# Expert 0's gather and gate projection in halves, with an earlier refill of its ring slot and merged semaphores

A Trainium2 kernel in raw Bass, reviewed for correctness before it was run.

## The reference

~~~python
import jax, jax.numpy as jnp
from jax import lax
import numpy as np
D_MODEL = 1024
BATCH = 1
SEQ = 256
DEPTH = 2
N_GMLP_GROUPS = 8
GMLP_GROUP_DIM = 64
GMLP_WIDTH = N_GMLP_GROUPS * GMLP_GROUP_DIM
CHUNK = 128
N_SB_HEADS = 8
SB_HEAD_DIM = 64
SB_WIDTH = N_SB_HEADS * SB_HEAD_DIM
SB_BLOCK = 128
EVEN_IN_WIDTH = 2 * GMLP_WIDTH + 3 * SB_WIDTH
EVEN_MIX_WIDTH = GMLP_WIDTH + SB_WIDTH
CONV_WIDTH = D_MODEL
CONV_K = 3
N_GROUPS = 4
EXPERTS_PER_GROUP = 8
N_EXPERTS = N_GROUPS * EXPERTS_PER_GROUP
EXPERT_TOP_K = 2
EXPERT_FF = 512
EPS = 1e-6
N_EVEN = (DEPTH + 1) // 2
N_ODD = DEPTH // 2
kernel_name = "hybrid_gmlp_stickbreak_shortconv_hmoe"
def rms_norm(x, gain):
    xf = x.astype(jnp.float32)
    y = xf * lax.rsqrt(jnp.mean(xf * xf, axis=-1, keepdims=True) + EPS)
    return (y * gain.astype(jnp.float32)).astype(x.dtype)
def chunked_spatial_gating(u, v, w_s, b_s, v_gain):
    b, s, g, d = v.shape
    v = rms_norm(v, v_gain)
    causal = jnp.tril(jnp.ones((CHUNK, CHUNK), dtype=bool))
    w = jnp.where(causal[None], w_s, jnp.zeros_like(w_s)).astype(v.dtype)
    vc = v.reshape(b, s // CHUNK, CHUNK, g, d)
    mixed = jnp.einsum('gts,bnsgd->bntgd', w, vc) + b_s.T.astype(v.dtype)[None, None, :, :, None]
    return u * mixed.reshape(b, s, g, d)
def stick_breaking_attention(q, k, v):
    b, s, h, d = q.shape
    nb = s // SB_BLOCK
    scale = d ** -0.5
    qb = q.reshape(b, nb, SB_BLOCK, h, d).transpose(1, 0, 2, 3, 4)
    kpos = jnp.arange(s)
    def block(args):
        qi, i = args
        z = jnp.einsum('bthd,bshd->bhts', qi, k).astype(jnp.float32) * scale
        qpos = i * SB_BLOCK + jnp.arange(SB_BLOCK)
        causal = kpos[None, :] < qpos[:, None]
        log_beta = jax.nn.log_sigmoid(z)
        log_keep = jnp.where(causal, jax.nn.log_sigmoid(-z), 0.0)
        suffix = lax.cumsum(log_keep, axis=3, reverse=True) - log_keep
        a = jnp.where(causal, jnp.exp(log_beta + suffix), 0.0)
        return jnp.einsum('bhts,bshd->bthd', a.astype(v.dtype), v)
    out = lax.map(block, (qb, jnp.arange(nb)))
    return out.transpose(1, 0, 2, 3, 4).reshape(b, s, h, d)
def short_conv_mixer(p, conv_w):
    gate_b, gate_c, h = jnp.split(p, 3, axis=-1)
    y = gate_c * h
    conv = lax.conv_general_dilated(
        y, conv_w.astype(y.dtype)[:, None, :],
        window_strides=(1,), padding=[(CONV_K - 1, 0)],
        dimension_numbers=('NWC', 'WIO', 'NWC'),
        feature_group_count=CONV_WIDTH)
    return gate_b * conv
def hierarchical_moe(x, w_router_group, w_router_expert, w_gate, w_up, w_down):
    b, s, d = x.shape
    t = x.reshape(-1, d)
    group_prob = jax.nn.softmax((t @ w_router_group).astype(jnp.float32), axis=-1)
    top_gp, top_g = lax.top_k(group_prob, 1)
    top_gp, top_g = top_gp[:, 0], top_g[:, 0]
    expert_logits = jnp.einsum('td,gde->tge', t, w_router_expert).astype(jnp.float32)
    sel_logits = jnp.take_along_axis(expert_logits, top_g[:, None, None], axis=1)[:, 0]
    top_el, top_e = lax.top_k(sel_logits, EXPERT_TOP_K)
    top_ep = jax.nn.softmax(top_el, axis=-1)
    expert_idx = top_g[:, None] * EXPERTS_PER_GROUP + top_e
    weights = top_gp[:, None] * top_ep
    combine = jnp.sum(jax.nn.one_hot(expert_idx, N_EXPERTS, dtype=jnp.float32) * weights[..., None], axis=1)
    combine = combine.astype(t.dtype)
    out = jnp.zeros_like(t)
    for e in range(N_EXPERTS):
        h = jax.nn.silu(t @ w_gate[e]) * (t @ w_up[e])
        out = out + combine[:, e:e + 1] * (h @ w_down[e])
    return out.reshape(b, s, d)
def setup_inputs(seed: int = 0) -> dict:
    key = jax.random.key(seed)
    ks = jax.random.split(key, 18)
    f32 = jnp.float32
    nrm = lambda k, shape, scale: jax.random.normal(k, shape, f32) * scale
    return {
        "x": jax.random.normal(ks[0], (BATCH, SEQ, D_MODEL), f32),
        "even_w_in": nrm(ks[1], (N_EVEN, D_MODEL, EVEN_IN_WIDTH), D_MODEL ** -0.5),
        "even_w_out": nrm(ks[2], (N_EVEN, EVEN_MIX_WIDTH, D_MODEL), EVEN_MIX_WIDTH ** -0.5),
        "gmlp_w_s": nrm(ks[3], (N_EVEN, N_GMLP_GROUPS, CHUNK, CHUNK), CHUNK ** -0.5),
        "gmlp_b_s": 1.0 + nrm(ks[4], (N_EVEN, N_GMLP_GROUPS, CHUNK), 0.1),
        "gmlp_v_gain": 1.0 + nrm(ks[5], (N_EVEN, N_GMLP_GROUPS, GMLP_GROUP_DIM), 0.05),
        "odd_w_in": nrm(ks[6], (N_ODD, D_MODEL, 3 * CONV_WIDTH), D_MODEL ** -0.5),
        "odd_conv_w": nrm(ks[7], (N_ODD, CONV_K, CONV_WIDTH), CONV_K ** -0.5),
        "odd_w_out": nrm(ks[8], (N_ODD, CONV_WIDTH, D_MODEL), CONV_WIDTH ** -0.5),
        "norm_mix": 1.0 + nrm(ks[9], (DEPTH, D_MODEL), 0.05),
        "norm_ffn": 1.0 + nrm(ks[10], (DEPTH, D_MODEL), 0.05),
        "router_group": nrm(ks[11], (DEPTH, D_MODEL, N_GROUPS), D_MODEL ** -0.5),
        "router_expert": nrm(ks[12], (DEPTH, N_GROUPS, D_MODEL, EXPERTS_PER_GROUP), D_MODEL ** -0.5),
        "w_gate": nrm(ks[13], (DEPTH, N_EXPERTS, D_MODEL, EXPERT_FF), D_MODEL ** -0.5),
        "w_up": nrm(ks[14], (DEPTH, N_EXPERTS, D_MODEL, EXPERT_FF), D_MODEL ** -0.5),
        "w_down": nrm(ks[15], (DEPTH, N_EXPERTS, EXPERT_FF, D_MODEL), EXPERT_FF ** -0.5),
        "norm_final": 1.0 + nrm(ks[16], (D_MODEL,), 0.05),
    }
def reference(x, even_w_in, even_w_out, gmlp_w_s, gmlp_b_s, gmlp_v_gain,
              odd_w_in, odd_conv_w, odd_w_out, norm_mix, norm_ffn,
              router_group, router_expert, w_gate, w_up, w_down, norm_final):
    b, s, _ = x.shape
    for l in range(DEPTH):
        h = rms_norm(x, norm_mix[l])
        i = l // 2
        if l % 2 == 0:
            p = h @ even_w_in[i]
            u, v, q, k, vv = jnp.split(
                p, [GMLP_WIDTH, 2 * GMLP_WIDTH, 2 * GMLP_WIDTH + SB_WIDTH,
                    2 * GMLP_WIDTH + 2 * SB_WIDTH], axis=-1)
            u = jax.nn.gelu(u, approximate=False).reshape(b, s, N_GMLP_GROUPS, GMLP_GROUP_DIM)
            v = jax.nn.gelu(v, approximate=False).reshape(b, s, N_GMLP_GROUPS, GMLP_GROUP_DIM)
            a_out = chunked_spatial_gating(u, v, gmlp_w_s[i], gmlp_b_s[i], gmlp_v_gain[i])
            heads = lambda t: t.reshape(b, s, N_SB_HEADS, SB_HEAD_DIM)
            b_out = stick_breaking_attention(heads(q), heads(k), heads(vv))
            mix = jnp.concatenate([a_out.reshape(b, s, GMLP_WIDTH),
                                   b_out.reshape(b, s, SB_WIDTH)], axis=-1) @ even_w_out[i]
        else:
            mix = short_conv_mixer(h @ odd_w_in[i], odd_conv_w[i]) @ odd_w_out[i]
        x = x + mix
        x = x + hierarchical_moe(rms_norm(x, norm_ffn[l]), router_group[l], router_expert[l],
                                 w_gate[l], w_up[l], w_down[l])
    return rms_norm(x, norm_final)
_drawn_inputs = setup_inputs
def setup_inputs(seed=0):
    import zlib
    import numpy as np
    out = dict(_drawn_inputs(seed))
    spreads = {}
    factors = {}
    for name, (base, spread) in spreads.items():
        noise = np.random.default_rng([zlib.crc32(name.encode()), seed]).standard_normal(out[name].shape)
        drawn = base * np.exp(spread * noise) if base else spread * noise
        out[name] = __import__('jax').numpy.asarray(drawn.astype(out[name].dtype))
    for name, factor in factors.items():
        out[name] = (out[name] * factor).astype(out[name].dtype)
    return out
~~~

## The kernel before

This version passed the check below.

Parts that the change does not touch are left out, as marked.

~~~python
from contextlib import ExitStack, contextmanager
import concourse.bass as bass
from concourse import mybir
F32 = mybir.dt.float32
F32R = mybir.dt.float32r
BF16 = mybir.dt.bfloat16
I32 = mybir.dt.int32
ALU = mybir.AluOpType
ACT = mybir.ActivationFunctionType
AX_X = mybir.AxisListType.X
P = 128
D = 1024
S = 256
TT = S // P
K = D // P
HK = K // 2
HD = 64
NH = 8
G = 4
EG = 8
NE = G * EG
FF = 512
CAP = 32
NP = P // CAP
FP = FF // NP
DP = D // NP
CONV = 3
RANKS = 256
EPS = 1e-6
BIG = 1e30
LINEAR = 40.0
RING = 9
LAG = 2
SLOT = 4096
TRI = 3
TURNS = NE // TRI
MAX_MORE = (S - 1) // CAP
MAX_TOTAL = 2 * S // CAP
L_EVEN = 0
EARLY = 2
RING_FIRST = (0, 1, 3)
MIDDLE = 5
PAUSE = MIDDLE * TRI - 1
SPARE_XG = 1
PER_MOE = 3 * NE - 3
L_MOE = [7, 7 + PER_MOE + 9]
L_ODD = 7 + PER_MOE
L_GAIN = L_MOE[1] + PER_MOE
HOLE = L_ODD + 8
FINE = 4 * TRI
LAST_TWO = (NE - 2, NE - 1)
ROLLED = FINE // TRI
QUARTERS = [range(2 * q, 2 * q + 2) for q in range(4)]
HALVES = [range(HK * h, HK * (h + 1)) for h in range(2)]
PIECES = [range(k, k + 1) for k in range(K)]
OPENING = PIECES[0:4] + QUARTERS[2:]
SPLIT = [L_EVEN + i for i in range(7)] + [L_ODD + i for i in range(8)]
def entry(l, e):
    return L_MOE[l] + 3 * (e - (e > EARLY))
def place(n):
# ... lines 61 to 65 left out
SINGLE = [z for z in SPLIT if z not in (L_EVEN, L_EVEN + 1, L_ODD)]
# ... lines 67 to 69 left out
            SINGLE += [entry(layer, expert) + mat for mat in range(3)]
    SINGLE += [entry(layer, NE - 2) + mat for mat in range(3)]
    SINGLE += [entry(layer, NE - 1) + mat for mat in range(2)]
SINGLE.append(L_GAIN)
WHOLE = [(layer, expert) for layer in range(2) for expert in range(NE) if is_whole(expert)]
HALVED = [L_EVEN + n + RING for n in range(3, 7)] + [L_ODD + n + RING for n in range(4, 8)]
def single_count(n):
    return sum((z <= n and place(z) == place(n)) * (2 if z in HALVED else 1) for z in SINGLE)
def whole_count(l, e):
    return sum((zl, ze) <= (l, e) and place(entry(zl, ze)) == place(entry(l, e)) for zl, ze in WHOLE)
def pieces(n):
    return {L_EVEN: PIECES, L_EVEN + 1: QUARTERS, L_ODD: QUARTERS}.get(n, HALVES)
def opening_of(part):
# ... lines 83 to 89 left out
def trunk(nc, x_in, even_first, even_second, even_w_in, even_w_out, gmlp_w_s, gmlp_b_s, columns,
          odd_first, odd_w_in, odd_w_out, norm_gains, router, expert_weights_in, last_down, norm_final, out):
    with ExitStack() as ctx:
        def sb(name, cols, dt=F32, rows=P):
            return ctx.enter_context(nc.sbuf_tensor(name, [rows, cols], dt))
        def sem(name):
            return ctx.enter_context(nc.semaphore(name))
        def sb_halves(name, cols, pieces=1):
            with ExitStack() as first:
                halves = [first.enter_context(nc.sbuf_tensor(f"{name}_halves{i}", [P, cols // pieces], F32R))
# ... lines 100 to 134 left out
        PAD = CONV - 1
# ... lines 136 to 154 left out
        TAIL = 6
# ... lines 156 to 165 left out
        HALO = NE // 2
# ... lines 167 to 191 left out
        psum = ctx.enter_context(nc.psum_tensor("psum", [P, 8, 512], F32))
        bank = [psum[:, i, :] for i in range(8)]
        score = [psum[:, 0, :], psum[:, 1, :], psum[:, 2:4, 0:S]]
        GU, YB, XB, BB = bank[4], bank[5], bank[6], bank[7]
        landed = [sem(f"landed{i}") for i in range(RING)]
        whole_landed = [sem(f"whole_landed{i}") for i in range(RING // 3)]
        gate_used, out_step = sem("gate_used"), sem("out_step")
        first_landed = [sem(f"first_landed{i}") for i in range(len(OPENING))]
        eps_ready = sem("eps_ready")
        quarter_landed = [sem(f"quarter_landed{j}") for j in range(NP)]
        early_landed = [sem(f"early_landed{i}") for i in range(2)]
        spare_landed = sem("spare_landed")
        x_loaded = [sem(f"x_loaded{t}") for t in range(TT)]
        gains_loaded, columns_loaded, router_loaded = sem("gains_loaded"), sem("columns_loaded"), sem("router_loaded")
        final_ready, scaled = sem("final_ready"), sem("scaled")
        squared, gained, ssq_ready, final_rstd = sem("squared"), sem("gained"), sem("ssq_ready"), sem("final_rstd")
        ws_loaded, bs_loaded, out_stored = sem("ws_loaded"), sem("bs_loaded"), sem("out_stored")
        pool_step, consts_ready = sem("pool_step"), sem("consts_ready")
        nones_ready = sem("nones_ready")
        router_ready = sem("router_ready")
        dve_step, act_step = sem("dve_step"), sem("act_step")
        x_ready = sem("x_ready")
        std_ready, rstd_ready = sem("std_ready"), sem("rstd_ready")
        half_out, x_new = sem("half_out"), sem("x_new")
        norm_sums, x_act = sem("norm_sums"), sem("x_act")
        scales_out, scales_ready = sem("scales_out"), sem("scales_ready")
        u_scaled = sem("u_scaled")
        norm_root, norm_inv, norm_diag = sem("norm_root"), sem("norm_inv"), sem("norm_diag")
        hi_made, lo_made = sem("hi_made"), sem("lo_made")
        w_hi, w_lo = sem("w_hi"), sem("w_lo")
        gate_made, even_hi, even_lo = sem("gate_made"), sem("even_hi"), sem("even_lo")
        mix_made, mix_hi_made, mix_lo_made = sem("mix_made"), sem("mix_hi_made"), sem("mix_lo_made")
        turned, x_turned = sem("turned"), sem("x_turned")
        xT_dve, xT_act = sem("xT_dve"), sem("xT_act")
        q_ready, q_taken = sem("q_ready"), sem("q_taken")
        k_ready, k_taken = sem("k_ready"), sem("k_taken")
        vv_ready, vv_taken = sem("vv_ready"), sem("vv_taken")
        v_ready, v_gelu = sem("v_ready"), sem("v_gelu")
        u_ready, u_gelu = sem("u_ready"), sem("u_gelu")
        ssv_ready, stdv_ready, vn_ready = sem("ssv_ready"), sem("stdv_ready"), sem("vn_ready")
        z_ready, clip_ready, ln_ready, sp_ready = sem("z_ready"), sem("clip_ready"), sem("ln_ready"), sem("sp_ready")
        s_ready, a_ready = sem("s_ready"), sem("a_ready")
# ... lines 234 to 239 left out
        ph_ready, y_made = sem("ph_ready"), sem("y_made")
        pb_ready = sem("pb_ready")
        logits_ready, tops_ready, exps_ready = sem("logits_ready"), sem("tops_ready"), sem("exps_ready")
        chosen_ready, rank_ready, extra_ready = sem("chosen_ready"), sem("rank_ready"), sem("extra_ready")
        counts_ready = sem("counts_ready")
        sel_ready, gathered = sem("sel_ready"), sem("gathered")
        xg_turned, xg_ready = sem("xg_turned"), sem("xg_ready")
        wsel_ready, cmb_turned, cmb_ready = sem("wsel_ready"), sem("cmb_turned"), sem("cmb_ready")
        gu_ready, silu_ready, h_ready = sem("gu_ready"), sem("silu_ready"), sem("h_ready")
        hhT_ready, y_ready, yy_ready = sem("hhT_ready"), sem("y_ready"), sem("yy_ready")
        xs = [{n: sem(f"x{n}{l}") for n in (
            "landed", "gate", "sel", "gathered", "raw", "xg", "gu", "silu", "h", "hhT", "turned", "evac", "y", "yy", "done")}
            for l in range(2)]
        block = ctx.enter_context(nc.Block())
        def slot(n):
            return ring[:, place(n) * SLOT:(place(n) + 1) * SLOT]
        def wide(n):
            return slot(n).rearrange("p (k f) -> p k f", k=K)
        def tall(n):
            return slot(n).rearrange("p (j d) -> p j d", j=4)
        def lo_slot(n):
# ... lines 261 to 263 left out
        def raw_part(n, part):
# ... lines 265 to 267 left out
            return slot(n)[:, 512 * ks.start:512 * ks.stop]
        def used_up(n):
            if n == HOLE:
                return used_up(L_ODD + 1)
# ... lines 272 to 288 left out
        def further(eng):
# ... lines 290 to 302 left out
            eng.nop()
        def after(l, e):
            return e + (NE * l + 1)
        @block.sync
        def _(sp):
            def load(n, src, dst):
                sp.dma_start(dst, src).then_inc(landed[place(n)], 16)
            def fill(n, src, dst):
                former = n - RING
                if is_split(former + LAG):
                    former += LAG
                if former >= 0:
                    sp.wait_ge(*used_up(former))
                load(n, src, dst)
            def piece_of(flat, ks, width):
                run = flat[P * width * ks.start:P * width * ks.stop]
                return run.rearrange("(p k f) -> p k f", p=P, f=width)
            def load_piece(n, src, part, landed_of):
                ks = pieces(n)[part]
                sp.dma_start(wide(n)[:, ks.start:ks.stop, :], piece_of(src, ks, 512)).then_inc(landed_of[part], 16)
            def load_early(l, i, ks):
                w = matrix(l, EARLY, i)
                for half in range(2):
                    sp.dma_start(early[l][i][half].rearrange("p (k f) -> p k f", k=HK)[:, ks, :],
                                 w[:, HK * half + ks.start:HK * half + ks.stop, :]).then_inc(early_landed[i], 16)
            def load_spare(l):
                sp.wait_ge(*((y_ready, after(l - 1, EARLY)) if l else used_up(L_EVEN)))
                sp.dma_start(spare, matrix(l, EARLY, 2)).then_inc(spare_landed, 16)
            def matrix(l, e, mat):
                w = expert_weights_in[l, e][:, SLOT * mat:SLOT * (mat + 1)]
                return w.rearrange("p (j d) -> p j d", j=4) if mat == 2 else w.rearrange("p (k f) -> p k f", k=K)
            def buffer(n, mat):
                return tall(n) if mat == 2 else wide(n)
            def first(l, i, mat):
                n = entry(l, RING_FIRST[i]) + mat
                fill(n, matrix(l, RING_FIRST[i], mat), buffer(n, mat))
            def first_half(l, i, mat, r, half):
                n = entry(l, RING_FIRST[i]) + mat
                whole_w = (L_EVEN + 5, L_ODD + 6)[l] + r
                sp.wait_ge(*(used_up(whole_w) if half else (out_step, 3 * l + 2 * r + 1)))
                k = range(0, 2) if mat == 2 else range(0, HK)
                k = slice(half * len(k), (half + 1) * len(k))
                sp.dma_start(buffer(n, mat)[:, k, :], matrix(l, RING_FIRST[i], mat)[:, k, :]).then_inc(landed[place(n)], 16)
            def second(l, e):
                for mat in range(3):
                    n = entry(l, e) + mat
                    fill(n, matrix(l, e, mat), buffer(n, mat))
            def whole(l, e, i, former):
                at = third(l, (i - 1) % TRI)
                sp.wait_ge(y_ready, after(l, former))
                sp.dma_start(ring[:, SLOT * 3 * at:SLOT * 3 * (at + 1)], expert_weights_in[l, e]).then_inc(whole_landed[at], 16)
            def turns(l, start, stop):
                with sp.Fori(start, stop) as b:
                    for i in range(TRI):
                        whole(l, b * TRI + i, i, b * TRI + (i - TRI))
            def overflow(l):
                X = xs[l]
# ... lines 360 to 379 left out
            def experts(l):
# ... lines 381 to 417 left out
                n = entry(l, NE - 1)
                sp.wait_ge(*used_up(n + 2 - RING))
                for j in range(NP):
                    sp.dma_start(tall(n + 2)[:, j, :], last_down[l, j]).then_inc(quarter_landed[j], 16)
            for i, ks in enumerate(OPENING):
                sp.dma_start(opening[:, ks.start:ks.stop, :], piece_of(even_first, ks, S + 512)).then_inc(first_landed[i], 16)
            for i in range(len(QUARTERS)):
                load_piece(L_EVEN + 1, even_second, i, quarter_landed)
# ... lines 426 to 436 left out
            for n, c in enumerate((2, 4, 0, 3, 5, 1)):
                if n == 0:
                    sp.wait_ge(*used_up(L_ODD - RING))
                    for i in range(len(QUARTERS)):
                        load_piece(L_ODD, odd_first, i, first_landed)
# ... lines 442 to 451 left out
        def _(pool):
            steps = [0]
            def link(ins):
                steps[0] += 1
                ins.then_inc(pool_step, 1)
                pool.wait_ge(pool_step, steps[0])
            def ramp(t, base, step, chan, op, fill):
                link(pool.affine_select(out=t[:, :], in_=t[:, :], compare_op=op, fill=fill, base=base,
                                        pattern=[[step, P]], channel_multiplier=chan))
            pool.memset(nones[:, :], -1.0).then_inc(nones_ready, 1)
            pool.memset(eps[:, :], EPS).then_inc(eps_ready, 1)
            pool.memset(nlin[:, :], -1.0)
            pool.memset(ident[:, :], 0.0)
            pool.memset(below[:, :], 1.0)
            pool.memset(upto[:, :], 1.0)
            pool.memset(diag[:, :], 0.0)
            pool.memset(ones16[:, :], 1.0)
# ... lines 469 to 481 left out
            pool.sem_inc(consts_ready, 1)
            pool.wait_ge(gains_loaded, 16)
            pool.wait_ge(router_loaded, 16)
            for l in range(2):
                gain = gains[:, 2 * l + 1, :].unsqueeze(2)
# ... lines 487 to 489 left out
        def _(act):
            steps = [0]
            def link(ins):
                steps[0] += 1
                ins.then_inc(act_step, 1)
                act.wait_ge(act_step, steps[0])
            act.dma_start(gains, norm_gains).then_inc(gains_loaded, 16)
            act.wait_ge(eps_ready, 1)
            preloads = [0]
            def preload(func):
                act.activation(junk[:, preloads[0]:preloads[0] + 1], eps[:, 0:1], func)
                preloads[0] += 1
            def weight_hi(n, part):
                ks = pieces(n)[part]
# ... lines 504 to 512 left out
                if n >= LAG:
                    act.wait_ge(*used_up(n - LAG))
                elif n == L_EVEN + 1:
                    act.wait_ge(w_lo, split_whole(L_EVEN))
                act.activation(hi_slot(n)[:, c], raw_part(n, part), ACT.Copy).then_inc(w_hi, 1)
            def norm_even(n):
                L, l = (L_ODD, 1) if n else (L_EVEN, 0)
# ... lines 520 to 538 left out
                        weight_hi(L + 1, part)
                else:
                    weight_hi(L, 0)
                    act.wait_ge(o_ready, TT + 1)
                    for t in range(TT):
                        act.activation(x[:, t, 512:1024].rearrange("p (c d) -> p c d", c=2),
                                       psum[:, 2:4, DP * t:DP * (t + 1)], ACT.Copy).then_inc(x_act, 1)
                    weight_hi(L, 1)
                    for j in range(4):
                        turned_hi(j)
                        if j < 2:
                            weight_hi(L, 2 + j)
                    act.wait_ge(x_act, TT)
                    act.wait_ge(x_ready, TT)
                for t in range(TT):
                    if n == 0:
                        act.wait_ge(x_loaded[t], 16)
                    act.activation(m[:, D * t:D * (t + 1)], x[:, t, :], ACT.Square, accum_out=ssq[:, t:t + 1]).then_inc(norm_sums, 1)
                act.wait_ge(norm_sums, TT * (l + 1))
                act.activation(ssq[:, :], ssq[:, :], ACT.Sqrt, bias=eps[:, 0:1], scale=1.0 / D).then_inc(norm_root, 1)
            def norm_ffn_roots(l):
                def root(t):
# ... lines 561 to 563 left out
                def copy_turned(t):
                    act.wait_ge(x_turned, 4 * l + 2 * t + 1)
                    act.activation(xT[:, 0:HK, P * t:P * (t + 1)], bank[4 + 2 * t][:, :].rearrange("p (k q) -> p k q", k=HK),
                                   ACT.Copy).then_inc(xT_act, 1)
                preload(ACT.Sqrt)
                act.wait_ge(x_new, 3 * l + 1)
# ... lines 570 to 575 left out
            def even():
                L = L_EVEN
# ... lines 578 to 587 left out
                LATE = 2
                def piece(i):
                    return att[i].rearrange("p (b t) -> p b t", b=2) if i == LATE else att[i]
                def logs(g):
# ... lines 592 to 599 left out
                    act.wait_ge(sp_ready, 3 * g + 1)
                    act.activation(low_hi, att[LATE], ACT.Copy).then_inc(low_hi_made, 1)
                def weights(g):
                    for i in (0, 1, LATE):
# ... lines 604 to 637 left out
            def odd():
                L = L_ODD
# ... lines 640 to 688 left out
            def more_experts(l):
                X = xs[l]
# ... lines 691 to 727 left out
        def _(dve):
# ... lines 729 to 733 left out
            def update(l):
                def add(t, c, out, count):
                    dve.wait_ge(out, count)
                    xt = x[:, t, 512 * c.start:512 * c.stop].rearrange("p (c d) -> p c d", d=512)
                    dve.tensor_tensor(xt, psum[:, 2 * t + c.start:2 * t + c.stop, :], xt, ALU.add).then_inc(x_new, 1)
                add(0, slice(0, 2), o_ready, (TT + 1) * l + 1)
                invert(l, 0)
# ... lines 741 to 751 left out
            def norm_even(n):
# ... lines 753 to 773 left out
                        weight_lo(L + 1, part)
                    dve.wait_ge(consts_ready, 1)
                else:
                    dve.wait_ge(o_ready, TT + 1)
                    for t in range(TT):
                        dve.tensor_copy(x[:, t, 0:512].rearrange("p (c d) -> p c d", c=2),
                                        psum[:, 0:2, DP * t:DP * (t + 1)]).then_inc(x_ready, 1)
                    for j in range(4):
                        weight_lo(L, j)
                        turned_lo(j)
                dve.wait_ge(norm_root, l + 1)
                dve.reciprocal(rstd[:, :], ssq[:, :]).then_inc(norm_inv, 1)
                dve.wait_ge(norm_inv, l + 1)
# ... lines 787 to 789 left out
            def take_scales(l):
                dve.wait_ge(scales_out, l + 1)
                dve.tensor_copy(token_scale[l], bank[(2, 6)[l]][:, 0:S]).then_inc(scales_ready, 1)
                dve.wait_ge(scales_ready, l + 1)
            def per_token(scale):
                return scale.unsqueeze(1).to_broadcast([P, 2, S])
            def copy_turned(l, t):
                dve.wait_ge(x_turned, 4 * l + 2 * t + 2)
                dve.tensor_copy(xT[:, HK:K, P * t:P * (t + 1)],
                                bank[5 + 2 * t][:, :].rearrange("p (k q) -> p k q", k=HK)).then_inc(xT_dve, 1)
            def even():
                L = L_EVEN
                def lo(i):
                    for half in range(2):
                        weight_lo(L + i, half)
                for part in range(2, len(QUARTERS)):
                    weight_lo(L + 1, part)
                take_scales(0)
                for j in range(2):
                    dve.wait_ge(q_ready, j + 1)
                    dve.scalar_tensor_tensor(out=qT[:, 2 * j:2 * j + 2, :], in0=bank[j][:, :].rearrange("p (j t) -> p j t", j=2),
                                             scalar=HD ** -0.5, in1=per_token(token_scale[0]),
                                             op0=ALU.mult, op1=ALU.mult).then_inc(q_taken, 1)
                lo(2)
                for j in range(2):
                    dve.wait_ge(k_ready, j + 1)
                    dve.tensor_tensor(kT[:, 2 * j:2 * j + 2, :], bank[6 + j][:, :].rearrange("p (j t) -> p j t", j=2),
                                      per_token(token_scale[0]), ALU.mult).then_inc(k_taken, 1)
                LATE = 2
                def piece(i):
                    return att[i].rearrange("p (b t) -> p b t", b=2) if i == LATE else att[i]
                def clip(g):
                    dve.wait_ge(z_ready, g + 1)
                    for i in (LATE, 0, 1):
# ... lines 824 to 837 left out
                for t in range(TT):
                    dve.wait_ge(v_gelu, t + 1)
                    link(dve.tensor_tensor(vsq, v[:, t, :], v[:, t, :], ALU.mult))
                    ins = dve.tensor_reduce(ssv[:, NH * t:NH * (t + 1)], vsq.rearrange("p (g c) -> p g c", g=NH),
                                            AX_X, ALU.add)
                    ins.then_inc(ssv_ready, 1) if t == TT - 1 else link(ins)
                clip(1)
                dve.wait_ge(stdv_ready, 1)
# ... lines 846 to 857 left out
                def scale_u(j):
                    dve.wait_ge(u_ready, j + 1)
                    dve.tensor_tensor(uT[:, 2 * j:2 * j + 2, :], bank[4 + j][:, :].rearrange("p (j t) -> p j t", j=2),
                                      per_token(token_scale[0]), ALU.mult).then_inc(u_scaled, 1)
                def mix_out(j):
                    dve.wait_ge(gate_ready, 2)
# ... lines 864 to 898 left out
            def odd():
                L = L_ODD
# ... lines 901 to 1042 left out
            def weigh(l, e):
# ... lines 1044 to 1048 left out
                return last
            def gather(l, e, i):
                dve.wait_ge(gathered, after(l, e))
                turn_gathered(i).then_inc(xg_turned, 1)
                dve.wait_ge(xg_turned, after(l, e))
                gain_gathered(l, i).then_inc(xg_ready, 1)
            def expert(l, T, i, last=False):
                e = T * TRI + i
                if not last:
                    choose((i + 1) % TRI, count[:, 1:CAP + 1], e + 1).then_inc(sel_ready, 1)
                dve.wait_ge(gu_ready, after(l, e))
                dve.wait_ge(silu_ready, after(l, e))
                dve.tensor_tensor(hh, GU[:, FP:2 * FP], sg, ALU.mult).then_inc(h_ready, 1)
                dve.wait_ge(h_ready, after(l, e))
                turn_h(last_hhT if last else hhT).then_inc(hhT_ready, 1)
                if last:
                    dve.wait_ge(y_ready, after(l, e))
                    dve.tensor_copy(yy, YB[:, 0:DP]).then_inc(yy_ready, 1)
                else:
                    gather(l, e + 1, (i + 1) % TRI)
                    dve.wait_ge(cmb_turned, after(l, e))
                    weigh(l, e + 1).then_inc(wsel_ready, 1)
            def moe(l):
                update(l)
                for t in range(TT):
                    copy_turned(l, t)
                invert(l, 1)
                fillers()
                route(l)
                choose(0, count[:, 1:CAP + 1], 0).then_inc(sel_ready, 1)
                gather(l, 0, 0)
                expert_weights(l)
                over_capacity(l)
                weigh(l, 0).then_inc(wsel_ready, 1)
                for i in range(TRI):
                    expert(l, 0, i)
                    if i == 0:
# ... lines 1086 to 1094 left out
            def more_experts(l):
                X = xs[l]
                with further(dve) as each:
                    dve.wait_ge(wsel_ready, after(l, PAUSE + 1))
                    with each() as (e, r, n):
                        dve.wait_ge(X["done"], n)
# ... lines 1101 to 1107 left out
                        last.then_inc(X["sel"], 1)
                        dve.wait_ge(X["gathered"], n)
                        turn_gathered(SPARE_XG).then_inc(X["raw"], 1)
                        dve.wait_ge(X["raw"], n)
                        gain_gathered(l, SPARE_XG).then_inc(X["xg"], 1)
                        dve.wait_ge(X["gu"], n)
                        dve.wait_ge(X["silu"], n)
                        dve.tensor_tensor(hh, GU[:, FP:2 * FP], sg, ALU.mult).then_inc(X["h"], 1)
                        dve.wait_ge(X["h"], n)
                        turn_h().then_inc(X["hhT"], 1)
# ... lines 1118 to 1144 left out
        def _(pe):
            def column_block(t, k):
                return x[:, t, :].rearrange("p (q k) -> p k q", k=K)[:, k, :]
            def turn_x_odd():
                def turn_x(j, t):
                    for kk in range(2):
                        last = pe.transpose(bank[4 + j][:, kk * S + t * P:kk * S + (t + 1) * P],
                                            column_block(t, 2 * j + kk), ident[:, :])
                    if t:
                        last.then_inc(turned, 1)
                pe.wait_ge(x_ready, TT)
                pe.wait_ge(x_act, TT)
                for j in range(4):
                    for t in range(TT):
                        turn_x(j, t)
            def turn_new_x(t):
                for k in range(K):
                    last = pe.transpose(bank[4 + 2 * t + k // HK][:, P * (k % HK):P * (k % HK + 1)],
# ... lines 1163 to 1172 left out
            PAIRS = ((0, 0), (0, 1), (1, 0))
            def halves(n, **dims):
                form = "p (k f) -> p k f" if "k" in dims else "p (j d) -> p j d"
                return [w.rearrange(form, **dims) for w in (hi_slot(n), lo_slot(n))]
            def channels(n, banks, ready, between=None):
                l = int(n >= L_ODD)
                first = is_first(n)
# ... lines 1180 to 1185 left out
                def last_product(c, k, last):
                    if c % 2 and k == K - 1:
                        last.then_inc(ready, 1)
                if not first:
                    pe.wait_ge(w_lo, split_whole(n))
# ... lines 1191 to 1259 left out
            def even():
                L = L_EVEN
# ... lines 1262 to 1311 left out
                                last = pe.matmul(o[:, lo:S], vv[:, keys, HD * one:HD * (one + 1)],
                                                 a[:, n * i:n * (i + 1)], start=keys == 0,
                                                 stop=keys == 1, skip_group_check=True)
                    last.then_inc(av_ready, 1)
                def first_scores():
                    pe.wait_ge(scales_ready, 1)
                    pe.wait_ge(q_taken, 2)
                    pe.wait_ge(k_taken, 2)
                    scores(0)
                tokens(L + 2, (4, 5), vv_ready, first_scores)
                tokens(L + 3, (6, 7), v_ready, lambda: suffixes(0))
                pe.wait_ge(vv_taken, 2)
                pe.wait_ge(v_gelu, 1)
                values(0, 6)
# ... lines 1326 to 1346 left out
                values(4, 4)
                project_out(L + 5, 0, lambda j: pe.wait_ge(even_lo, j + 1 if j < 4 else 4 + (j - 2) // 2))
            def odd():
                L = L_ODD
# ... lines 1351 to 1358 left out
                    channels(L + 3 * s + 1, (2, 3), ph_ready)
                    if s:
                        pe.wait_ge(mix_made, 2)
                    channels(L + 3 * s + 2, (4, 5), pb_ready)
                pe.wait_ge(y_made, 4)
                project_out(L + 6, 1, lambda j: pe.wait_ge(mix_lo_made, j // 2 + 1))
            def gate_up(w_of, block_of, lo):
                for k in range(K):
                    for part in range(NP):
                        last = pe.matmul(GU[CAP * part:CAP * (part + 1), lo:lo + FP], block_of(k),
                                         w_of(k)[:, FP * part:FP * (part + 1)], start=k == 0, stop=k == K - 1)
                return last
            def down(w, h=hhT, wait_part=None):
                for f in range(NP):
                    if wait_part:
# ... lines 1374 to 1385 left out
            def turn_wsel():
                for t in range(TT):
                    last = pe.transpose(BB[:, P * t:P * (t + 1)], wsel[:, t, :], ident[:, :])
                return last
            def gather(i):
                for t in range(TT):
                    for part in range(NP):
# ... lines 1393 to 1395 left out
            def scatter_result(l, e, first=False):
                pe.wait_ge(yy_ready, after(l, e))
                pe.wait_ge(cmb_ready, after(l, e))
                return scatter(first)
            def gate_and_up(l, e, wait_weights, w_of, i):
                pe.wait_ge(xg_ready, after(l, e))
                for mat, used in enumerate((gate_used, gu_ready)):
                    wait_weights(mat)
                    gate_up(w_of(mat), lambda k: xg[:, i, k, :], FP * mat).then_inc(used, 1)
            def combine(l, e):
                if not isinstance(e, int) or e:
                    scatter_result(l, e - 1, first=isinstance(e, int) and e == 1)
                pe.wait_ge(wsel_ready, after(l, e))
                turn_wsel().then_inc(cmb_turned, 1)
            def gather_next(l, e, i):
                pe.wait_ge(sel_ready, after(l, e + 1))
                gather((i + 1) % TRI).then_inc(gathered, 1)
            def expert(l, e, i, wait_weights, w_of, w_down):
                gate_and_up(l, e, wait_weights, w_of, i)
                combine(l, e)
                gather_next(l, e, i)
                pe.wait_ge(hhT_ready, after(l, e))
                wait_weights(2)
                down(w_down).then_inc(y_ready, 1)
            def first_expert(l, e):
                n = entry(l, e)
                expert(l, e, e, lambda mat: wait_landed(pe, n + mat), lambda mat: lambda k: wide(n + mat)[:, k, :],
                       tall(n + 2))
            def early_expert(l):
                halves = [[w.rearrange("p (k f) -> p k f", k=HK) for w in early[l][mat]] for mat in range(2)]
                def wait_weights(mat):
                    if mat < 2:
                        pe.wait_ge(early_landed[mat], (32, 96)[mat] * (l + 1))
                    else:
                        pe.wait_ge(spare_landed, 16 * (l + 1))
                expert(l, EARLY, EARLY, wait_weights, lambda mat: lambda k: halves[mat][k // HK][:, k % HK, :], spare)
            def apart_expert(l, T, i):
                n = entry(l, TRI + i)
                def wait_weights(mat):
                    pe.wait_ge(landed[place(n + mat)], (T + (single_count(n + mat) - 1)) * 16)
                expert(l, T * TRI + i, i, wait_weights, lambda mat: lambda k: wide(n + mat)[:, k, :], tall(n + 2))
            def whole_expert(l, T, i):
                n = entry(l, FINE + i)
                def wait_weights(mat):
                    if mat == 0:
                        pe.wait_ge(whole_landed[place(n) // 3], (T + (whole_count(l, FINE + i) - ROLLED)) * 16)
                expert(l, T * TRI + i, i, wait_weights, lambda mat: lambda k: wide(n + mat)[:, k, :], tall(n + 2))
            def last_experts(l):
                e, f = LAST_TWO
                n, z = entry(l, e), entry(l, f)
                gate_and_up(l, e, lambda mat: wait_landed(pe, n + mat), lambda mat: lambda k: wide(n + mat)[:, k, :], e % TRI)
                combine(l, e)
                gather_next(l, e, e % TRI)
                pe.wait_ge(hhT_ready, after(l, e))
                gate_and_up(l, f, lambda mat: wait_landed(pe, z + mat), lambda mat: lambda k: wide(z + mat)[:, k, :], f % TRI)
                keep_busy(9, XB)
                wait_landed(pe, n + 2)
                down(tall(n + 2)).then_inc(y_ready, 1)
                combine(l, f)
                pe.wait_ge(hhT_ready, after(l, f))
                down(tall(z + 2), last_hhT, lambda part: pe.wait_ge(quarter_landed[part], 16 * (l + 2))).then_inc(y_ready, 1)
            def moe(l):
                pe.wait_ge(x_new, 3 * l + 1)
# ... lines 1459 to 1478 left out
                keep_busy(2)
                pe.wait_ge(sel_ready, after(l, 0))
                gather(0).then_inc(gathered, 1)
                keep_busy(3)
                for e in range(TRI):
                    if e == EARLY:
                        early_expert(l)
                    else:
                        first_expert(l, e)
                with pe.Fori(1, ROLLED) as T:
                    for i in range(TRI):
                        apart_expert(l, T, i)
                with pe.Fori(ROLLED, MIDDLE) as T:
                    for i in range(TRI):
# ... lines 1493 to 1501 left out
            def more_experts(l):
                X = xs[l]
                pe.wait_ge(extra_ready, l + 1)
                with further(pe) as each:
                    xw, xt = xb.rearrange("p (k f) -> p k f", k=K), xb.rearrange("p (j d) -> p j d", j=4)
                    scatter_result(l, PAUSE).then_inc(X["done"], 1)
                    with each() as (e, r, n):
                        pe.wait_ge(X["sel"], n)
                        gather(SPARE_XG).then_inc(X["gathered"], 1)
                        pe.wait_ge(X["xg"], n)
                        for mat in range(2):
                            pe.wait_ge(X["landed"], n * 48 - 16 * (2 - mat))
                            gate_up(lambda k: xw[:, k, :], lambda k: xg[:, SPARE_XG, k, :], FP * mat).then_inc(X[("gate", "gu")[mat]], 1)
                        turn_wsel().then_inc(X["turned"], 1)
                        pe.wait_ge(X["evac"], n)
                        pe.wait_ge(X["hhT"], n)
                        pe.wait_ge(X["landed"], n * 48)
                        down(xt).then_inc(X["y"], 1)
                        pe.wait_ge(X["yy"], n)
                        scatter().then_inc(X["done"], 1)
                    pe.wait_ge(X["sel"], each.total + 2)
            pe.wait_ge(nones_ready, 1)
            keep_busy(9)
            even()
            moe(0)
            turn_x_odd()
            odd()
            moe(1)
def kernel(**inputs):
# ... lines 1531 to 1536 left out
    def row_blocks(w):
        return w.reshape(-1, 4, P, D).transpose(0, 2, 1, 3)
    def by_partition(rows):
        return rows.reshape(len(rows), P, -1).transpose(1, 0, 2)
    taps = given["odd_conv_w"][0].reshape(CONV * K, P).T
# ... lines 1542 to 1566 left out
    for name, array in laid_out.items():
        a = np.ascontiguousarray(array)
        arrays[f"in_{name}"] = a
        args.append(nc.dram_tensor(f"in_{name}", a.shape, mybir.dt.from_np(a.dtype), kind="ExternalInput").ap())
    args.append(nc.dram_tensor("out", (1, S, D), F32, kind="ExternalOutput").ap())
# ... lines 1572 to 1574 left out
~~~

## The change

At the start of each MoE layer the tensor engine waits for the whole gathered block before expert 0 can begin. The change turns and scales that block in two halves, so the first four gate products start while the vector engine prepares the other four. It also refills the freed half of expert 0's gate slot with the first half of expert 4's gate matrix, one half earlier than before. Several semaphores are merged in pairs to pay for the two new ones.

~~~diff
--- before.py
+++ after.py
@@ -72,8 +72,9 @@
     SINGLE += [entry(layer, NE - 1) + mat for mat in range(2)]
 SINGLE.append(L_GAIN)
 WHOLE = [(layer, expert) for layer in range(2) for expert in range(NE) if is_whole(expert)]
 HALVED = [L_EVEN + n + RING for n in range(3, 7)] + [L_ODD + n + RING for n in range(4, 8)]
+HALVED += [entry(layer, EARLY + 2) for layer in range(2)]
 def single_count(n):
     return sum((z <= n and place(z) == place(n)) * (2 if z in HALVED else 1) for z in SINGLE)
 def whole_count(l, e):
     return sum((zl, ze) <= (l, e) and place(entry(zl, ze)) == place(entry(l, e)) for zl, ze in WHOLE)
@@ -196,9 +197,8 @@
         landed = [sem(f"landed{i}") for i in range(RING)]
         whole_landed = [sem(f"whole_landed{i}") for i in range(RING // 3)]
         gate_used, out_step = sem("gate_used"), sem("out_step")
         first_landed = [sem(f"first_landed{i}") for i in range(len(OPENING))]
-        eps_ready = sem("eps_ready")
         quarter_landed = [sem(f"quarter_landed{j}") for j in range(NP)]
         early_landed = [sem(f"early_landed{i}") for i in range(2)]
         spare_landed = sem("spare_landed")
         x_loaded = [sem(f"x_loaded{t}") for t in range(TT)]
@@ -206,15 +206,15 @@
         final_ready, scaled = sem("final_ready"), sem("scaled")
         squared, gained, ssq_ready, final_rstd = sem("squared"), sem("gained"), sem("ssq_ready"), sem("final_rstd")
         ws_loaded, bs_loaded, out_stored = sem("ws_loaded"), sem("bs_loaded"), sem("out_stored")
         pool_step, consts_ready = sem("pool_step"), sem("consts_ready")
-        nones_ready = sem("nones_ready")
+        first_consts = sem("first_consts")
         router_ready = sem("router_ready")
         dve_step, act_step = sem("dve_step"), sem("act_step")
-        x_ready = sem("x_ready")
+        x_copied = sem("x_copied")
         std_ready, rstd_ready = sem("std_ready"), sem("rstd_ready")
         half_out, x_new = sem("half_out"), sem("x_new")
-        norm_sums, x_act = sem("norm_sums"), sem("x_act")
+        norm_sums = sem("norm_sums")
         scales_out, scales_ready = sem("scales_out"), sem("scales_ready")
         u_scaled = sem("u_scaled")
         norm_root, norm_inv, norm_diag = sem("norm_root"), sem("norm_inv"), sem("norm_diag")
         hi_made, lo_made = sem("hi_made"), sem("lo_made")
@@ -222,10 +222,9 @@
         gate_made, even_hi, even_lo = sem("gate_made"), sem("even_hi"), sem("even_lo")
         mix_made, mix_hi_made, mix_lo_made = sem("mix_made"), sem("mix_hi_made"), sem("mix_lo_made")
         turned, x_turned = sem("turned"), sem("x_turned")
         xT_dve, xT_act = sem("xT_dve"), sem("xT_act")
-        q_ready, q_taken = sem("q_ready"), sem("q_taken")
-        k_ready, k_taken = sem("k_ready"), sem("k_taken")
+        q_ready, k_ready, qk_taken = sem("q_ready"), sem("k_ready"), sem("qk_taken")
         vv_ready, vv_taken = sem("vv_ready"), sem("vv_taken")
         v_ready, v_gelu = sem("v_ready"), sem("v_gelu")
         u_ready, u_gelu = sem("u_ready"), sem("u_gelu")
         ssv_ready, stdv_ready, vn_ready = sem("ssv_ready"), sem("stdv_ready"), sem("vn_ready")
@@ -242,9 +241,10 @@
         logits_ready, tops_ready, exps_ready = sem("logits_ready"), sem("tops_ready"), sem("exps_ready")
         chosen_ready, rank_ready, extra_ready = sem("chosen_ready"), sem("rank_ready"), sem("extra_ready")
         counts_ready = sem("counts_ready")
         sel_ready, gathered = sem("sel_ready"), sem("gathered")
-        xg_turned, xg_ready = sem("xg_turned"), sem("xg_ready")
+        xg_turned, xg_first, xg_ready = sem("xg_turned"), sem("xg_first"), sem("xg_ready")
+        gate_half_used = sem("gate_half_used")
         wsel_ready, cmb_turned, cmb_ready = sem("wsel_ready"), sem("cmb_turned"), sem("cmb_ready")
         gu_ready, silu_ready, h_ready = sem("gu_ready"), sem("silu_ready"), sem("h_ready")
         hhT_ready, y_ready, yy_ready = sem("hhT_ready"), sem("y_ready"), sem("yy_ready")
         xs = [{n: sem(f"x{n}{l}") for n in (
@@ -345,9 +345,15 @@
                 sp.dma_start(buffer(n, mat)[:, k, :], matrix(l, RING_FIRST[i], mat)[:, k, :]).then_inc(landed[place(n)], 16)
             def second(l, e):
                 for mat in range(3):
                     n = entry(l, e) + mat
-                    fill(n, matrix(l, e, mat), buffer(n, mat))
+                    if n in HALVED:
+                        sp.wait_ge(gate_half_used, l + 1)
+                        load(n, matrix(l, e, mat)[:, 0:HK, :], wide(n)[:, 0:HK, :])
+                        sp.wait_ge(*used_up(n - RING))
+                        load(n, matrix(l, e, mat)[:, HK:K, :], wide(n)[:, HK:K, :])
+                    else:
+                        fill(n, matrix(l, e, mat), buffer(n, mat))
             def whole(l, e, i, former):
                 at = third(l, (i - 1) % TRI)
                 sp.wait_ge(y_ready, after(l, former))
                 sp.dma_start(ring[:, SLOT * 3 * at:SLOT * 3 * (at + 1)], expert_weights_in[l, e]).then_inc(whole_landed[at], 16)
@@ -457,10 +463,11 @@
                 pool.wait_ge(pool_step, steps[0])
             def ramp(t, base, step, chan, op, fill):
                 link(pool.affine_select(out=t[:, :], in_=t[:, :], compare_op=op, fill=fill, base=base,
                                         pattern=[[step, P]], channel_multiplier=chan))
-            pool.memset(nones[:, :], -1.0).then_inc(nones_ready, 1)
-            pool.memset(eps[:, :], EPS).then_inc(eps_ready, 1)
+            pool.memset(nones[:, :], -1.0).then_inc(first_consts, 1)
+            pool.wait_ge(first_consts, 1)
+            pool.memset(eps[:, :], EPS).then_inc(first_consts, 1)
             pool.memset(nlin[:, :], -1.0)
             pool.memset(ident[:, :], 0.0)
             pool.memset(below[:, :], 1.0)
             pool.memset(upto[:, :], 1.0)
@@ -493,9 +500,9 @@
                 steps[0] += 1
                 ins.then_inc(act_step, 1)
                 act.wait_ge(act_step, steps[0])
             act.dma_start(gains, norm_gains).then_inc(gains_loaded, 16)
-            act.wait_ge(eps_ready, 1)
+            act.wait_ge(first_consts, 2)
             preloads = [0]
             def preload(func):
                 act.activation(junk[:, preloads[0]:preloads[0] + 1], eps[:, 0:1], func)
                 preloads[0] += 1
@@ -541,16 +548,15 @@
                     weight_hi(L, 0)
                     act.wait_ge(o_ready, TT + 1)
                     for t in range(TT):
                         act.activation(x[:, t, 512:1024].rearrange("p (c d) -> p c d", c=2),
-                                       psum[:, 2:4, DP * t:DP * (t + 1)], ACT.Copy).then_inc(x_act, 1)
+                                       psum[:, 2:4, DP * t:DP * (t + 1)], ACT.Copy).then_inc(x_copied, 1)
                     weight_hi(L, 1)
                     for j in range(4):
                         turned_hi(j)
                         if j < 2:
                             weight_hi(L, 2 + j)
-                    act.wait_ge(x_act, TT)
-                    act.wait_ge(x_ready, TT)
+                    act.wait_ge(x_copied, 2 * TT)
                 for t in range(TT):
                     if n == 0:
                         act.wait_ge(x_loaded[t], 16)
                     act.activation(m[:, D * t:D * (t + 1)], x[:, t, :], ACT.Square, accum_out=ssq[:, t:t + 1]).then_inc(norm_sums, 1)
@@ -776,9 +782,9 @@
                 else:
                     dve.wait_ge(o_ready, TT + 1)
                     for t in range(TT):
                         dve.tensor_copy(x[:, t, 0:512].rearrange("p (c d) -> p c d", c=2),
-                                        psum[:, 0:2, DP * t:DP * (t + 1)]).then_inc(x_ready, 1)
+                                        psum[:, 0:2, DP * t:DP * (t + 1)]).then_inc(x_copied, 1)
                     for j in range(4):
                         weight_lo(L, j)
                         turned_lo(j)
                 dve.wait_ge(norm_root, l + 1)
@@ -808,14 +814,14 @@
                 for j in range(2):
                     dve.wait_ge(q_ready, j + 1)
                     dve.scalar_tensor_tensor(out=qT[:, 2 * j:2 * j + 2, :], in0=bank[j][:, :].rearrange("p (j t) -> p j t", j=2),
                                              scalar=HD ** -0.5, in1=per_token(token_scale[0]),
-                                             op0=ALU.mult, op1=ALU.mult).then_inc(q_taken, 1)
+                                             op0=ALU.mult, op1=ALU.mult).then_inc(qk_taken, 1)
                 lo(2)
                 for j in range(2):
                     dve.wait_ge(k_ready, j + 1)
                     dve.tensor_tensor(kT[:, 2 * j:2 * j + 2, :], bank[6 + j][:, :].rearrange("p (j t) -> p j t", j=2),
-                                      per_token(token_scale[0]), ALU.mult).then_inc(k_taken, 1)
+                                      per_token(token_scale[0]), ALU.mult).then_inc(qk_taken, 1)
                 LATE = 2
                 def piece(i):
                     return att[i].rearrange("p (b t) -> p b t", b=2) if i == LATE else att[i]
                 def clip(g):
@@ -1051,8 +1057,21 @@
                 dve.wait_ge(gathered, after(l, e))
                 turn_gathered(i).then_inc(xg_turned, 1)
                 dve.wait_ge(xg_turned, after(l, e))
                 gain_gathered(l, i).then_inc(xg_ready, 1)
+            def first_gather(l):
+                dve.wait_ge(gathered, after(l, 0))
+                rows = XB[:, 0:DP].rearrange("p (q k) -> p k q", k=K)
+                gain = gains[:, 2 * l + 1, :].unsqueeze(2).to_broadcast([P, K, CAP])
+                for h, ready in enumerate((xg_first, xg_ready)):
+                    ks = slice(HK * h, HK * (h + 1))
+                    turn = dve.transpose(xg[:, 0, ks, :], rows[:, ks, :])
+                    if h == 0:
+                        link(turn)
+                    else:
+                        turn.then_inc(xg_turned, 1)
+                        dve.wait_ge(xg_turned, after(l, 0))
+                    dve.tensor_tensor(xg[:, 0, ks, :], xg[:, 0, ks, :], gain[:, ks, :], ALU.mult).then_inc(ready, 1)
             def expert(l, T, i, last=False):
                 e = T * TRI + i
                 if not last:
                     choose((i + 1) % TRI, count[:, 1:CAP + 1], e + 1).then_inc(sel_ready, 1)
@@ -1075,9 +1094,9 @@
                 invert(l, 1)
                 fillers()
                 route(l)
                 choose(0, count[:, 1:CAP + 1], 0).then_inc(sel_ready, 1)
-                gather(l, 0, 0)
+                first_gather(l)
                 expert_weights(l)
                 over_capacity(l)
                 weigh(l, 0).then_inc(wsel_ready, 1)
                 for i in range(TRI):
@@ -1151,10 +1170,9 @@
                         last = pe.transpose(bank[4 + j][:, kk * S + t * P:kk * S + (t + 1) * P],
                                             column_block(t, 2 * j + kk), ident[:, :])
                     if t:
                         last.then_inc(turned, 1)
-                pe.wait_ge(x_ready, TT)
-                pe.wait_ge(x_act, TT)
+                pe.wait_ge(x_copied, 2 * TT)
                 for j in range(4):
                     for t in range(TT):
                         turn_x(j, t)
             def turn_new_x(t):
@@ -1314,10 +1332,9 @@
                                                  stop=keys == 1, skip_group_check=True)
                     last.then_inc(av_ready, 1)
                 def first_scores():
                     pe.wait_ge(scales_ready, 1)
-                    pe.wait_ge(q_taken, 2)
-                    pe.wait_ge(k_taken, 2)
+                    pe.wait_ge(qk_taken, 4)
                     scores(0)
                 tokens(L + 2, (4, 5), vv_ready, first_scores)
                 tokens(L + 3, (6, 7), v_ready, lambda: suffixes(0))
                 pe.wait_ge(vv_taken, 2)
@@ -1361,10 +1378,10 @@
                         pe.wait_ge(mix_made, 2)
                     channels(L + 3 * s + 2, (4, 5), pb_ready)
                 pe.wait_ge(y_made, 4)
                 project_out(L + 6, 1, lambda j: pe.wait_ge(mix_lo_made, j // 2 + 1))
-            def gate_up(w_of, block_of, lo):
-                for k in range(K):
+            def gate_up(w_of, block_of, lo, ks=range(K)):
+                for k in ks:
                     for part in range(NP):
                         last = pe.matmul(GU[CAP * part:CAP * (part + 1), lo:lo + FP], block_of(k),
                                          w_of(k)[:, FP * part:FP * (part + 1)], start=k == 0, stop=k == K - 1)
                 return last
@@ -1416,8 +1433,26 @@
                 gather_next(l, e, i)
                 pe.wait_ge(hhT_ready, after(l, e))
                 wait_weights(2)
                 down(w_down).then_inc(y_ready, 1)
+            def expert_zero(l):
+                n = entry(l, 0)
+                def weights_of(mat):
+                    return lambda k: wide(n + mat)[:, k, :]
+                def block_of(k):
+                    return xg[:, 0, k, :]
+                wait_landed(pe, n)
+                pe.wait_ge(xg_first, l + 1)
+                gate_up(weights_of(0), block_of, 0, HALVES[0]).then_inc(gate_half_used, 1)
+                pe.wait_ge(xg_ready, after(l, 0))
+                gate_up(weights_of(0), block_of, 0, HALVES[1]).then_inc(gate_used, 1)
+                wait_landed(pe, n + 1)
+                gate_up(weights_of(1), block_of, FP).then_inc(gu_ready, 1)
+                combine(l, 0)
+                gather_next(l, 0, 0)
+                pe.wait_ge(hhT_ready, after(l, 0))
+                wait_landed(pe, n + 2)
+                down(tall(n + 2)).then_inc(y_ready, 1)
             def first_expert(l, e):
                 n = entry(l, e)
                 expert(l, e, e, lambda mat: wait_landed(pe, n + mat), lambda mat: lambda k: wide(n + mat)[:, k, :],
                        tall(n + 2))
@@ -1482,8 +1517,10 @@
                 keep_busy(3)
                 for e in range(TRI):
                     if e == EARLY:
                         early_expert(l)
+                    elif e == 0:
+                        expert_zero(l)
                     else:
                         first_expert(l, e)
                 with pe.Fori(1, ROLLED) as T:
                     for i in range(TRI):
@@ -1519,9 +1556,9 @@
                         down(xt).then_inc(X["y"], 1)
                         pe.wait_ge(X["yy"], n)
                         scatter().then_inc(X["done"], 1)
                     pe.wait_ge(X["sel"], each.total + 2)
-            pe.wait_ge(nones_ready, 1)
+            pe.wait_ge(first_consts, 1)
             keep_busy(9)
             even()
             moe(0)
             turn_x_odd()
~~~

## The check

The check is the build for the chip, then a run in the instruction-level simulator with its race detector on. The run must end, and the outputs must be finite and agree with the reference within bounds. The ways it can end:

A. it passes
B. a data race: two accesses to the same memory (SBUF, PSUM or DRAM) that nothing orders, a PSUM bank conflict among them
C. a semaphore race: a wait that different increments can meet, or an increment or clear that is not ordered with a wait and can change what the wait sees
D. deadlock or hang: instructions wait on each other for ever, whether the build finds the cycle, the simulator stops, or the run times out
E. NaN or inf turns up in an output or on the way
F. wrong values: finite, but they differ from the reference by more than the check allows
G. a read of memory that was never written or still holds another tile's data, or an access out of bounds
H. the build refuses the kernel: no space, an operand or instruction that the hardware rules do not allow, or a check of the builder such as low-precision accumulation
I. the chip stops the program with an error

## The review, before the run

**Ring slot of expert 0's gate (least trusted).** `HALVED` gains `entry(layer, 4)`, which is 16 for layer 0 and 118 for layer 1.
- Nine entries earlier lie 7 and 109, expert 0's gate. The old `fill` used the same predecessor, because 9 and 111 are not in `SPLIT`, so `used_up(n - RING)` is unchanged.
- The first half writes `wide(n)[:, 0:HK, :]` after `sp.wait_ge(gate_half_used, l + 1)`. The tensor engine raises that once per layer, on the last matmul over `HALVES[0]`. Matmuls finish in order, so k = 0..3 have been read by then.
- The second half still waits for the old condition.

**Landed counts.** Expert 4's gate now adds 32 to `landed[place(n)]`, and `single_count` counts it twice.
- In `apart_expert` at T=1, i=1 the wait is `single_count * 16`, which covers both halves. At T=2 and T=3 one more load each is added, as before.
- Later entries at that place use the same function, so the extra 16 carries into layer 1.
- No wait asks for the value between the halves. Expert 0's own wait on that semaphore precedes `gate_half_used`, so the new load cannot satisfy it early.
- 16 and 118 do not collide with 12–15 or 113–116, which `first_half` loads.

**xg and XB.** `first_gather` waits for `gathered`, turns blocks k = 0..3, and orders the in-place multiply with `link(turn)`. It then raises `xg_first`. The second half uses `xg_turned` and `xg_ready`.
- Each of the three rises once for expert 0 per layer, so `after(l, 0)` and `l + 1` match.
- The vector transpose works on 32×32 blocks, so cutting along k changes no block.
- The tensor engine reads `xg[:, 0, 0:4, :]` while the vector engine writes `xg[:, 0, 4:8, :]`. These are disjoint.
- The next gather into `XB` follows `pe.wait_ge(xg_ready, after(l, 0))`, so both transposes have read bank 6.

**PSUM.** The early gate half writes bank 4 while the vector engine reads bank 6. Earlier bank 4 readers come before the same point in vector program order. `start=k == 0` and `stop=k == K - 1` hold across the two calls. Nothing else is issued on the tensor engine between them, so accumulation order and values are unchanged.

**expert_zero against expert.** `gate_used`, `gu_ready`, `cmb_turned`, `gathered` and `y_ready` each rise once, in the old order. `combine(l, 0)` skips the scatter as before. Other callers of `gate_up` keep the default `ks=range(K)`.

**Merged semaphores.**
- `first_consts`: the pool waits for 1 before the `eps` memset raises 2. A tensor-engine wait for 1 therefore means `nones`, and the scalar-engine wait for 2 means both.
- `x_copied`: two increments come from the scalar engine and two from the vector engine. Every wait is for 4, the total, so no subset can satisfy it. The scalar engine issues its two copies before `turned_hi`, so no cycle forms with `turn_x_odd`.
- `qk_taken`: four vector increments and a single wait for 4.
- Six semaphores go and five come, so the number needed falls by one.

**Hang.** `gate_half_used` depends only on expert 0's weights, loaded earlier on the same queue, and on `xg_first`. The vector engine reaches `xg_first` without needing expert 4. The added `link` sits outside any hardware loop, so its Python count holds.

**Build.** `gain[:, ks, :]` slices a broadcast view, and the transpose has the old form with four blocks. The bodies of `turn_gathered` and `gain_gathered` are not shown, so a dtype view used there and missing here is a small risk. So is a stale use of a removed semaphore name in hidden lines.

Chances: A 86%, B 4%, C 3%, D 2%, E 0.5%, F 1.5%, G 1%, H 2%, I 0%.
Forecast: A

## The result

The version passed the check. It also gave the right result on a Trainium2 chip.

## Why

**The refilled slot.** Expert 4's gate matrix is entry 16 in layer 0 and 118 in layer 1. Nine entries earlier are 7 and 109, expert 0's gate.
- The early DMA writes only `wide(n)[:, 0:HK, :]`. It follows `sp.wait_ge(gate_half_used, l + 1)`, raised by the last matmul of `gate_up(weights_of(0), block_of, 0, HALVES[0])`. That call reads k = 0 to 3 and no more.
- The half with k = 4 to 7 keeps the old guard, `sp.wait_ge(*used_up(n - RING))`.
- Had both halves been loaded after the first wait, the second would have overwritten weights that `HALVES[1]` was still to read (not run).

**The landing count.** The entry now adds 32 to its `landed` semaphore where it added 16.
- `HALVED += [entry(layer, EARLY + 2) for layer in range(2)]` makes `single_count` count it twice. `apart_expert` at T = 1, i = 1 waits for `single_count * 16`, so both halves must have landed.
- Without that line `second` would not split the load at all. Had it split the load without the count, this wait and later ones at the same place would fall 16 short, and matmuls could start with half a matrix in flight (not run).
- Counting twice but loading once would leave a wait that is never met (not run).
- The two halves share a semaphore and may be in flight together. This is harmless because no wait asks for a value between them.

**The two halves of xg.** `first_gather` turns four blocks, waits through `link(turn)`, multiplies in place and raises `xg_first` from the multiply.
- The tensor engine reads these blocks only after `pe.wait_ge(xg_first, l + 1)`. The other four are written meanwhile at different addresses and read after `xg_ready`.
- Raising `xg_first` from the transpose would have let matmuls read blocks without their gain (not run).
- Each of `xg_first` and `gate_half_used` rises once per layer, so `l + 1` is exact.

**PSUM.** The new overlap is matmuls into `GU`, bank 4, while the vector engine reads `XB`, bank 6. The banks differ.
- `XB` is next written by `gather_next(l, 0, 0)`, after `pe.wait_ge(xg_ready, after(l, 0))`, which follows both transposes.
- The gate sum spans two calls, but `start=k == 0, stop=k == K - 1` tests the real k, so k = 4 does not restart the sum. On the chip, a test against the first k of each call would have dropped half the product (not run).
- The up product shares bank 4 and begins only after both gate calls. A start there between the halves would have cleared the written-bits of the open gate sum, by the bank-wide clearing that the Trainium skill describes in "PSUM — Partial Sum Buffer".

**Merged semaphores.** `x_copied` collects two increments from each of two engines, and `qk_taken` four from one. Every wait asks for the total of 4, so no mixture of arrivals can meet it early.
- `first_consts` has waits for both 1 and 2. `pool.wait_ge(first_consts, 1)` stands before the `eps` memset, so the value 1 always means `nones`.

**Not settled.** `place`, most of `used_up`, `wait_landed`, the loop that puts expert 4's entries into `SINGLE`, the bodies of `turn_gathered` and `gain_gathered`, and the call order in `experts` are in lines left out. That they fit the change rests on the passing run. No run shows the version with any one guard removed.

## On a chip

The simulator runs one model of timing. The Trainium skill, in "DMA: Bandwidth & Descriptors", records that two DMAs in flight on one semaphore can meet a partial wait before the first has landed; this code waits only for the sum of the two halves. The version also gave the right result on a Trainium2 chip, but nothing shown says how many runs that was.

## The review in hindsight

The forecast was right. The deciding step was the landed count: "Expert 4's gate now adds 32 to `landed[place(n)]`, and `single_count` counts it twice", joined to "No wait asks for the value between the halves." With the split guards on the slot, that closed the riskiest place.

One step was too narrow. "Earlier bank 4 readers come before the same point in vector program order" overlooks the scalar engine, whose `copy_turned` reads `bank[4 + 2 * t]`, which is bank 4 at t = 0. Vector program order does not cover that read. The chain to `xg_first` covers it: it needs `gathered`, which needs `sel_ready`, which follows the routing built on the turned tokens. The wait that ties the scalar copy into that chain is in lines left out. The old gate matmuls also came after `gathered`, so the change kept the same chain and the verdict did not suffer.

## What to carry to other kernels

When one load is split in two, recount every later wait on its semaphore, and guard each half by every reader of the bytes that it overwrites. When an accumulation is split over calls, test start and stop against the whole range, and let no other group start in that bank and quadrant in between. When semaphores are merged, wait only for the total and check that no increment of a later round can help to meet it, or order the increments so that each smaller value has one meaning.
